# A change to a kernel

A Trainium2 kernel in Tile. Each change is traced through the code before it is run; then its result is given, and at the end why.

## The reference

~~~python
import math
import jax, jax.numpy as jnp
from jax import lax
import numpy as np
D_MODEL = 1024
BATCH = 1
SEQ = 1024
DEPTH = 1
CHUNK = 64
HEAD_DIM = 64
D_A = 384
HEADS_A = D_A // HEAD_DIM
D_B = 256
HEADS_B = D_B // HEAD_DIM
D_C = 384
HEADS_C = D_C // HEAD_DIM
D_MIX = D_A + D_B + D_C
IN_COLS = 2 * D_A + 3 * D_B + 2 * D_C
CONV_A_WIDTH = 31
CONV_B_WIDTH = 3
SG_BLOCK = 128
PEER_HEADS = 8
D_KEY = 256
N_KEYS = 128
N_EXPERTS = N_KEYS * N_KEYS
TOPK = 16
PEER_BLOCK = 128
PLE_DIM = 256
EPS = 1e-6
kernel_name = "hybrid_conv_sgmlp_peer_trunk"
def rmsnorm(x, g):
    xf = x.astype(jnp.float32)
    y = xf * lax.rsqrt(jnp.mean(xf * xf, axis=-1, keepdims=True) + EPS)
    return (y * g.astype(jnp.float32)).astype(x.dtype)
def group_layernorm(x, g, b, heads):
    shp = x.shape
    xf = x.astype(jnp.float32).reshape(shp[:-1] + (heads, shp[-1] // heads))
    m = jnp.mean(xf, axis=-1, keepdims=True)
    var = jnp.mean(jnp.square(xf - m), axis=-1, keepdims=True)
    y = ((xf - m) * lax.rsqrt(var + EPS)).reshape(shp)
    return (y * g.astype(jnp.float32) + b.astype(jnp.float32)).astype(x.dtype)
def causal_dwconv(x, w):
    k = w.shape[0]
    return lax.conv_general_dilated(
        x, w.astype(x.dtype)[:, None, :], window_strides=(1,), padding=[(k - 1, 0)],
        dimension_numbers=("NWC", "WIO", "NWC"), feature_group_count=x.shape[-1])
def conformer_conv(za, conv_w, conv_b, ln_g, ln_b):
    val, gate = jnp.split(za, 2, axis=-1)
    y = val * jax.nn.sigmoid(gate)
    y = causal_dwconv(y, conv_w) + conv_b.astype(y.dtype)
    y = group_layernorm(y, ln_g, ln_b, HEADS_A)
    return jax.nn.silu(y)
def short_gated_conv(zb, conv_w):
    bg, cg, xb = jnp.split(zb, 3, axis=-1)
    return bg * causal_dwconv(cg * xb, conv_w)
def spatial_gating(zc, ln_g, ln_b, w_s, b_s):
    u, v = jnp.split(zc, 2, axis=-1)
    bsz, s, _ = v.shape
    v = group_layernorm(v, ln_g, ln_b, HEADS_C)
    vb = v.reshape(bsz, s // SG_BLOCK, SG_BLOCK, HEADS_C, HEAD_DIM)
    pos = jnp.arange(SG_BLOCK)
    mask = (pos[None, :] // CHUNK) <= (pos[:, None] // CHUNK)
    ws = jnp.where(mask[None], w_s, 0).astype(v.dtype)
    mixed = jnp.einsum("hij,bnjhc->bnihc", ws, vb) + b_s.T.astype(v.dtype)[None, None, :, :, None]
    return u * mixed.reshape(bsz, s, D_C)
def peer(n, w_q, sub_keys, expert_u, expert_v):
    bsz, s, d = n.shape
    t = bsz * s
    nf = n.reshape(t, d)
    q = (nf @ w_q).reshape(t, PEER_HEADS, D_KEY)
    q1, q2 = q[..., : D_KEY // 2], q[..., D_KEY // 2:]
    s1 = jnp.einsum("thd,hkd->thk", q1, sub_keys[:, 0])
    s2 = jnp.einsum("thd,hkd->thk", q2, sub_keys[:, 1])
    v1, i1 = lax.top_k(s1, TOPK)
    v2, i2 = lax.top_k(s2, TOPK)
    cand = (v1[..., :, None] + v2[..., None, :]).reshape(t, PEER_HEADS, TOPK * TOPK)
    vals, ci = lax.top_k(cand, TOPK)
    e1 = jnp.take_along_axis(i1, ci // TOPK, axis=-1)
    e2 = jnp.take_along_axis(i2, ci % TOPK, axis=-1)
    idx = (e1 * N_KEYS + e2).reshape(t, PEER_HEADS * TOPK)
    gates = jax.nn.softmax(vals.astype(jnp.float32), axis=-1).astype(n.dtype)
    gates = gates.reshape(t, PEER_HEADS * TOPK)
    nblk = t // PEER_BLOCK
    def block(args):
        xb, ib, gb = args
        ug = expert_u[ib]
        act = jax.nn.gelu(jnp.einsum("td,tkd->tk", xb, ug)) * gb
        vg = expert_v[ib]
        return jnp.einsum("tk,tkd->td", act, vg)
    out = lax.map(block, (nf.reshape(nblk, PEER_BLOCK, d),
                          idx.reshape(nblk, PEER_BLOCK, PEER_HEADS * TOPK),
                          gates.reshape(nblk, PEER_BLOCK, PEER_HEADS * TOPK)))
    return out.reshape(bsz, s, d)
def setup_inputs(seed: int = 0) -> dict:
    key = jax.random.key(seed)
    ks = jax.random.split(key, 24)
    L, D = DEPTH, D_MODEL
    nrm = lambda k, shp, sc: jax.random.normal(k, shp, jnp.float32) * sc
    gain = lambda k, shp: 1.0 + 0.05 * jax.random.normal(k, shp, jnp.float32)
    return {
        "x": nrm(ks[0], (BATCH, SEQ, D), 1.0),
        "p": nrm(ks[1], (DEPTH, BATCH, SEQ, PLE_DIM), 1.0),
        "g_mix": gain(ks[2], (L, D)),
        "w_in": nrm(ks[3], (L, D, IN_COLS), D ** -0.5),
        "conv_a_w": nrm(ks[4], (L, CONV_A_WIDTH, D_A), CONV_A_WIDTH ** -0.5),
        "conv_a_b": nrm(ks[5], (L, D_A), 0.02),
        "ln_a_g": gain(ks[6], (L, D_A)),
        "ln_a_b": nrm(ks[7], (L, D_A), 0.02),
        "conv_b_w": nrm(ks[8], (L, CONV_B_WIDTH, D_B), CONV_B_WIDTH ** -0.5),
        "ln_c_g": gain(ks[9], (L, D_C)),
        "ln_c_b": nrm(ks[10], (L, D_C), 0.02),
        "w_s": nrm(ks[11], (L, HEADS_C, SG_BLOCK, SG_BLOCK), 0.5 * SG_BLOCK ** -0.5),
        "b_s": gain(ks[12], (L, HEADS_C, SG_BLOCK)),
        "w_out": nrm(ks[13], (L, D_MIX, D), D_MIX ** -0.5),
        "g_ffn": gain(ks[14], (L, D)),
        "w_q": nrm(ks[15], (L, D, PEER_HEADS * D_KEY), D ** -0.5),
        "sub_keys": nrm(ks[16], (L, PEER_HEADS, 2, N_KEYS, D_KEY // 2), (D_KEY // 2) ** -0.5),
        "expert_u": nrm(ks[17], (L, N_EXPERTS, D), D ** -0.5),
        "expert_v": nrm(ks[18], (L, N_EXPERTS, D), 0.1),
        "g_ple": gain(ks[19], (L, D)),
        "w_pe": nrm(ks[20], (L, PLE_DIM, D), PLE_DIM ** -0.5),
        "w_pg": nrm(ks[21], (L, D, D), D ** -0.5),
        "g_final": gain(ks[22], (D,)),
    }
def reference(x, p, g_mix, w_in, conv_a_w, conv_a_b, ln_a_g, ln_a_b, conv_b_w, ln_c_g, ln_c_b,
              w_s, b_s, w_out, g_ffn, w_q, sub_keys, expert_u, expert_v, g_ple, w_pe, w_pg,
              g_final):
    h = x
    for i in range(DEPTH):
        a = rmsnorm(h, g_mix[i])
        z = a @ w_in[i]
        za = z[..., : 2 * D_A]
        zb = z[..., 2 * D_A: 2 * D_A + 3 * D_B]
        zc = z[..., 2 * D_A + 3 * D_B:]
        ya = conformer_conv(za, conv_a_w[i], conv_a_b[i], ln_a_g[i], ln_a_b[i])
        yb = short_gated_conv(zb, conv_b_w[i])
        yc = spatial_gating(zc, ln_c_g[i], ln_c_b[i], w_s[i], b_s[i])
        h = h + jnp.concatenate([ya, yb, yc], axis=-1) @ w_out[i]
        h = h + peer(rmsnorm(h, g_ffn[i]), w_q[i], sub_keys[i], expert_u[i], expert_v[i])
        gate = jax.nn.sigmoid(rmsnorm(h, g_ple[i]) @ w_pg[i])
        h = h + (p[i] @ w_pe[i]) * gate
    return rmsnorm(h, g_final)
_drawn_inputs = setup_inputs
def setup_inputs(seed=0):
    import zlib
    import numpy as np
    out = dict(_drawn_inputs(seed))
    spreads = {}
    factors = {'conv_a_b': 4.803,
     'ln_a_g': 3.258,
     'ln_a_b': 8.0,
     'ln_c_g': 5.779,
     'ln_c_b': 23.134,
     'b_s': 2.678,
     'g_ffn': 6.657,
     'g_ple': 38.203}
    for name, (base, spread) in spreads.items():
        noise = np.random.default_rng([zlib.crc32(name.encode()), seed]).standard_normal(out[name].shape)
        drawn = base * np.exp(spread * noise) if base else spread * noise
        out[name] = __import__('jax').numpy.asarray(drawn.astype(out[name].dtype))
    for name, factor in factors.items():
        out[name] = (out[name] * factor).astype(out[name].dtype)
    return out
~~~

## The kernel

This version passes the check below.

~~~python
from contextlib import ExitStack
import concourse.bass as bass
import concourse.tile as tile
from concourse import mybir
from concourse._compat import with_exitstack
from concourse.masks import make_identity
F32 = mybir.dt.float32
F32R = mybir.dt.float32r
BF = mybir.dt.bfloat16
I32 = mybir.dt.int32
U32 = mybir.dt.uint32
AF = mybir.ActivationFunctionType
OP = mybir.AluOpType
AX = mybir.AxisListType
P = 128
D = 1024
S = 1024
EPS = 1e-6
NEG = -3.4028234663852886e38
NH = 8
K = 16
@with_exitstack
def trunk(ctx: ExitStack, tc: tile.TileContext, x, pT, w_inF, w_inV, chan, ln_c, w_sT, b_s, w_out, g_row,
          w_q, skT, expert_u, expert_uT, expert_v, w_pe, w_pg, out):
    nc = tc.nc
    const = ctx.enter_context(tc.tile_pool(name="const", bufs=1))
    small = ctx.enter_context(tc.tile_pool(name="small", bufs=4))
    pick = ctx.enter_context(tc.tile_pool(name="pick", bufs=3))
    dram = ctx.enter_context(tc.tile_pool(name="dram", bufs=1, space=bass.MemoryType.DRAM))
    def row_const(pool, name, src, i, n):
        t = pool.tile([P, n], F32, name=name)
        nc.sync.dma_start(t, bass.AP(tensor=src.tensor, offset=src.offset + i * n, ap=[[0, P], [1, n]]))
        return t
    ident = const.tile([P, P], F32, name="ident")
    make_identity(nc, ident)
    half = const.tile([P, 8], F32, name="half")
    nc.vector.memset(half, -0.5)
    eps = const.tile([P, 1], F32, name="eps")
    nc.vector.memset(eps, EPS)
    ch = const.tile([P, chan.shape[1]], F32, name="ch")
    nc.sync.dma_start(ch, chan)
    o = 93
    conv_a_b, ln_a_g, ln_a_b = ch[:, o:o + 3], ch[:, o + 3:o + 6], ch[:, o + 6:o + 9]
    conv_b_w = ch[:, o + 9:o + 15]
    g_mix, g_ple = ch[:, o + 15:o + 23], ch[:, o + 23:o + 31]
    g_ffn = row_const(const, "g_ffn", g_row, 0, D)
    rB = const.tile([P, 8], F32, name="rB")
    UAT, GAT, RATE = 6, 6, 3
    MOD, ONV, LNV = 4, 1, 1
    PM, PR, LM, LP = 2, (0,), 4, ()
    FG, BG = 3, 5
    DENSE = (2, 3, 4, 5)
    MIXED = 0
    GATHER = (1, 6, 7)
    UE, WR, PH = 1, 9, [f'wpg0{c}' for c in range(8)]
    NA = len(DENSE)
    TABLE = DENSE + (MIXED,)
    NT = len(TABLE)
    h1d = [dram.tile([P, D], F32, name=f"h1d{t}") for t in range(8)]
    h2d = {t: dram.tile([P, D], F32, name=f"h2d{t}") for t in GATHER}
    nTd = dram.tile([P, 8, NA * P], F32, name="nTd")
    TG = 32
    Wd = {t: dram.tile([P, P // TG, P, TG], F32, name=f"Wd{t}") for t in TABLE}
    fctx = ExitStack()
    work = fctx.enter_context(tc.tile_pool(name="work", bufs=2))
    gath = fctx.enter_context(tc.tile_pool(name="gathF", bufs=FG))
    group = fctx.enter_context(tc.tile_pool(name="group", bufs=1))
    wstream = fctx.enter_context(tc.tile_pool(name="wstream", bufs=2))
    rowp = fctx.enter_context(tc.tile_pool(name="rowp", bufs=2))
    fconst = fctx.enter_context(tc.tile_pool(name="fconst", bufs=1))
    wbp = fctx.enter_context(tc.tile_pool(name="wbp", bufs=2))
    psum = fctx.enter_context(tc.tile_pool(name="psum", bufs=2, space=bass.MemoryType.PSUM))
    identr = fconst.tile([P, P], F32R, name="identr")
    nc.vector.tensor_copy(identr, ident)
    onesr = fconst.tile([P, P], F32R, name="onesr")
    nc.vector.tensor_scalar(onesr, ident, 0.0, 1.0, op0=OP.mult, op1=OP.add)
    niota = fconst.tile([P, P], F32R, name="niota")
    blk = fconst.tile([P, P], F32, name="blk")
    iota = fconst.tile([P, P], F32, name="iota")
    nc.gpsimd.iota(iota, pattern=[[1, P]], base=0, channel_multiplier=0, allow_small_or_imprecise_dtypes=True)
    nc.vector.tensor_scalar(niota, iota, -1.0 / P, None, op0=OP.mult)
    nc.vector.memset(blk, 0.0)
    nc.vector.memset(blk[0:64, 0:64], 1.0 / 64)
    nc.vector.memset(blk[64:128, 64:128], 1.0 / 64)
    iota16 = fconst.tile([P, 2 * K, K], BF, name="iota16")
    nc.gpsimd.iota(iota16, pattern=[[0, 2 * K], [1, K]], base=0, channel_multiplier=0,
                   allow_small_or_imprecise_dtypes=True)
    lnc = fconst.tile([P, 2, 384], F32, name="lnc")
    nc.sync.dma_start(lnc, bass.AP(tensor=ln_c.tensor, offset=ln_c.offset, ap=[[0, P], [384, 2], [1, 384]]))
    wsT = fconst.tile([P, 6, P], F32, name="wsT")
    nc.sync.dma_start(wsT, w_sT)
    nc.vector.memset(wsT[64:128, :, 0:64], 0.0)
    bs = fconst.tile([P, 3, P], F32, name="bs")
    for h in range(2):
        nc.sync.dma_start(bs[h * 64:h * 64 + 64],
                          bass.AP(tensor=b_s.tensor, offset=b_s.offset + h * P, ap=[[0, 64], [2 * P, 3], [1, P]]))
    halo_a = fconst.tile([P, 3, 30], F32, name="halo_a")
    nc.vector.memset(halo_a, 0.0)
    halo_b = fconst.tile([P, 2, 2], F32, name="halo_b")
    nc.vector.memset(halo_b, 0.0)
    def rms(h, junk, tag, r=None):
        ss = small.tile([P, 2], F32, name="ss" + tag)
        nc.scalar.activation(junk, h, AF.Square, accum_out=ss[:, 0:1])
        nc.vector.tensor_scalar(ss[:, 1:2], ss[:, 0:1], 1.0 / D, EPS, op0=OP.mult, op1=OP.add)
        if r is None:
            r = small.tile([P, 1], F32, name="r" + tag)
        nc.gpsimd.tensor_tensor(r, ss[:, 1:2], half[:, 0:1], op=OP.pow)
        return r
    def transpose_rows(dst, src, g=None, tag="mm"):
        for c0 in range(0, 8, 4):
            pt = psum.tile([P, 4, P], F32, name=tag)
            for c in range(4):
                nc.tensor.transpose(pt[:, c], src[:, (c0 + c) * P:(c0 + c + 1) * P], ident)
            if g is None:
                nc.scalar.copy(dst[:, c0:c0 + 4], pt)
            else:
                for c in range(4):
                    nc.scalar.activation(dst[:, c0 + c], pt[:, c], AF.Copy, scale=g[:, c0 + c:c0 + c + 1])
    picks, keys, weights = {}, {}, {}
    def mix_in(t0, nt):
        T = nt * P
        aT = group.tile([P, 8, T], F32, name="aT")
        for t in range(nt):
            a = rowp.tile([P, D], F32, name="a")
            nc.sync.dma_start(a, x[(t0 + t) * P:(t0 + t + 1) * P])
            r = rms(a, rowp.tile([P, D], BF, name="junk1", bufs=1), "1")
            nc.scalar.activation(a, a, AF.Copy, scale=r)
            transpose_rows(aT[:, :, t * P:(t + 1) * P], a, g_mix, tag="z")
        yT = group.tile([P, 8, T], F32, name="yT")
        def zchunks(*js):
            pz = psum.tile([P, 2, T], F32, name="z")
            for i, j in enumerate(js):
                w = wstream.tile([P, 8, P], F32, name="w1", bufs=2)
                nc.sync.dma_start(w, w_inF[j])
                for c in range(8):
                    nc.tensor.matmul(pz[:, i], w[:, c], aT[:, c], start=c == 0, stop=c == 7)
            return [pz[:, i] for i in range(len(js))]
        yas, accs = [], []
        for j in range(3):
            pg, pv = zchunks(3 + j, j)
            sg = work.tile([P, T], F32, name="sg")
            nc.scalar.activation(sg, pg, AF.Sigmoid)
            ya = work.tile([P, 30 + T], F32, name="ya", bufs=3)
            nc.scalar.copy(ya[:, 0:30], halo_a[:, j])
            nc.vector.tensor_mul(ya[:, 30:], pv, sg)
            nc.scalar.copy(halo_a[:, j], ya[:, T:T + 30])
            yas.append(ya)
        for j in range(3):
            acc = work.tile([P, T], F32, name="cacc", bufs=3)
            nc.scalar.activation(acc, yas[j][:, 0:T], AF.Identity, scale=ch[:, j * 31:j * 31 + 1],
                                 bias=conv_a_b[:, j:j + 1])
            accs.append(acc)
        for k in range(1, 31):
            for j in range(3):
                nc.vector.scalar_tensor_tensor(accs[j], yas[j][:, k:k + T], ch[:, j * 31 + k:j * 31 + k + 1],
                                               accs[j], op0=OP.mult, op1=OP.add)
        for j in range(2):
            pc, px = zchunks(8 + j, 10 + j)
            cg = work.tile([P, T], F32, name="sg")
            nc.scalar.copy(cg, pc)
            m = work.tile([P, 2 + T], F32, name="mb")
            nc.scalar.copy(m[:, 0:2], halo_b[:, j])
            nc.vector.tensor_mul(m[:, 2:], px, cg)
            nc.scalar.copy(halo_b[:, j], m[:, T:T + 2])
            acc = work.tile([P, T], F32, name="bacc")
            nc.scalar.activation(acc, m[:, 0:T], AF.Copy, scale=conv_b_w[:, j * 3:j * 3 + 1])
            for k in range(1, 3):
                nc.vector.scalar_tensor_tensor(acc, m[:, k:k + T], conv_b_w[:, j * 3 + k:j * 3 + k + 1], acc,
                                               op0=OP.mult, op1=OP.add)
            pb, = zchunks(6 + j)
            nc.vector.tensor_mul(yT[:, 3 + j], pb, acc)
        vn = group.tile([P, nt, 384], F32, name="vn")
        for s in range(3):
            wv = wstream.tile([P, 8, P], F32, name="w1", bufs=2)
            nc.sync.dma_start(wv, w_inV[s])
            for t in range(nt):
                pv = psum.tile([P, 2, 64], F32, name="z")
                for c in range(8):
                    nc.tensor.matmul(pv, aT[:, c, t * P:(t + 1) * P], wv[:, c], start=c == 0, stop=c == 7)
                nc.scalar.copy(vn[:, t, s * P:s * P + P], pv.rearrange("p h c -> p (h c)"))
        for t in range(nt):
            st = small.tile([P, 4, 6], F32, name="st")
            vc = vn[:, t].rearrange("p (h c) -> p h c", h=6)
            nc.vector.tensor_reduce(st[:, 0], vc, axis=AX.X, op=OP.add)
            nc.vector.tensor_scalar(st[:, 1], st[:, 0], 1.0 / 64, None, op0=OP.mult)
            nc.vector.tensor_sub(vc, vc, st[:, 1, :, None].to_broadcast([P, 6, 64]))
            sq = work.tile([P, 6, 64], F32, name="vsq", bufs=1)
            nc.scalar.activation(sq, vc, AF.Square)
            nc.vector.tensor_reduce(st[:, 2], sq, axis=AX.X, op=OP.add)
            nc.vector.tensor_scalar(st[:, 3], st[:, 2], 1.0 / 64, EPS, op0=OP.mult, op1=OP.add)
            rv = small.tile([P, 6], F32, name="rv")
            nc.gpsimd.tensor_tensor(rv, st[:, 3], half[:, 0:6], op=OP.pow)
            nc.vector.tensor_mul(vc, vc, rv[:, :, None].to_broadcast([P, 6, 64]))
            nc.vector.tensor_mul(vn[:, t], vn[:, t], lnc[:, 0])
            nc.vector.tensor_add(vn[:, t], vn[:, t], lnc[:, 1])
        for js in ((0, 1), (2,)):
            for j, pu in zip(js, zchunks(*[12 + j for j in js])):
                u = work.tile([P, nt, P], F32, name="sg")
                nc.scalar.copy(u.rearrange("p a b -> p (a b)"), pu)
                pm = psum.tile([P, nt, P], F32, name="z")
                for t in range(nt):
                    for h in range(2):
                        hh = 2 * j + h
                        nc.tensor.matmul(pm[h * 64:h * 64 + 64, t], vn[:, t, hh * 64:hh * 64 + 64], wsT[:, hh],
                                         start=True, stop=True)
                mx = work.tile([P, nt, P], F32, name="bacc")
                nc.vector.tensor_add(mx, pm, bs[:, j:j + 1].to_broadcast([P, nt, P]))
                nc.vector.tensor_mul(yT[:, 5 + j].rearrange("p (a b) -> p a b", a=nt), mx, u)
        for j in range(3):
            acc = accs[j]
            pm = psum.tile([P, 2, T], F32, name="z")
            nc.tensor.matmul(pm[:, 0], blk, acc, start=True, stop=True)
            xc = work.tile([P, T], F32, name="xc")
            nc.vector.tensor_sub(xc, acc, pm[:, 0])
            sq = work.tile([P, T], F32, name="csq")
            nc.scalar.activation(sq, xc, AF.Square)
            nc.tensor.matmul(pm[:, 1], blk, sq, start=True, stop=True)
            rs = work.tile([P, T], F32, name="csq")
            nc.scalar.activation(rs, pm[:, 1], AF.Sqrt, bias=eps)
            nc.vector.reciprocal(rs, rs)
            nc.vector.tensor_mul(xc, xc, rs)
            nc.scalar.activation(yT[:, j], xc, AF.Silu, bias=ln_a_b[:, j:j + 1], scale=ln_a_g[:, j:j + 1])
        return yT
    def mix_out(t0, nt, yT):
        T = nt * P
        nT = group.tile([P, 8, T], F32, name="nT")
        hs = rowp.tile([P, nt, D], F32, name="h", bufs=1)
        nc.sync.dma_start(hs, x[t0 * P:(t0 + nt) * P].rearrange("(t p) d -> p t d", p=P))
        for s in range(8):
            w = wstream.tile([P, 8, P], F32, name="wo", bufs=2)
            nc.sync.dma_start(w, w_out[s])
            po = psum.tile([P, nt, P], F32, name="mm")
            for t in range(nt):
                for c in range(8):
                    nc.tensor.matmul(po[:, t], yT[:, c, t * P:(t + 1) * P], w[:, c], start=c == 0, stop=c == 7)
            h = hs[:, :, s * P:s * P + P]
            nc.vector.tensor_add(h, po, h)
            fill()
        for t in range(nt):
            h = hs[:, t]
            nc.sync.dma_start(h1d[t0 + t], h)
            r = rms(h, rowp.tile([P, D], BF, name="junk2", bufs=1), "2", rB[:, t0 + t:t0 + t + 1])
            nc.vector.scalar_tensor_tensor(h, h, r, g_ffn, op0=OP.mult, op1=OP.mult)
            transpose_rows(nT[:, :, t * P:(t + 1) * P], h)
        if t0 in DENSE:
            a0 = DENSE.index(t0) * P
            nc.sync.dma_start(nTd[:, :, a0:a0 + T], nT)
        return nT
    def choose(t0, nt, nT):
        T = nt * P
        top = []
        for t in range(nt):
            tv = work.tile([P, 2, NH, K], F32, name="tv")
            ti = work.tile([P, 2, NH, K], U32, name="ti")
            top.append((tv, ti))
        for h in range(NH):
            pq = psum.tile([P, 2, T], F32, name="mm")
            sk = wstream.tile([P, 2, P], F32, name="sk", bufs=2)
            nc.sync.dma_start(sk, skT[:, 2 * h:2 * h + 2])
            for side in range(2):
                w = wstream.tile([P, 8, P], F32, name="w3", bufs=2)
                nc.sync.dma_start(w, w_q[2 * h + side])
                for c in range(8):
                    nc.tensor.matmul(pq[:, side], w[:, c], nT[:, c], start=c == 0, stop=c == 7)
            q = work.tile([P, 2, T], F32, name="q", bufs=1)
            nc.scalar.copy(q, pq)
            ps = psum.tile([P, nt, 2, P], F32, name="mm")
            s = work.tile([P, nt, 2, P], F32, name="s")
            for t in range(nt):
                for side in range(2):
                    nc.tensor.matmul(ps[:, t, side], q[:, side, t * P:(t + 1) * P], sk[:, side],
                                     start=True, stop=True)
            nc.scalar.copy(s, ps)
            for t in range(nt):
                tv, ti = top[t]
                for side in range(2):
                    top16(tv[:, side, h], ti[:, side, h], s[:, t, side])
            fill()
        for t in range(nt):
            picks[t0 + t] = select(t0 + t, *top[t])
    filler, last, n_gt = [], [], [0]
    def fill():
        for _ in range(RATE):
            while filler:
                if next(filler[0], None) is None:
                    filler.pop(0)
                    continue
                break
    def top16(v, i, s):
        nc.vector.max(v[:, 0:8], s)
        nc.vector.max_index(i[:, 0:8], v[:, 0:8], s)
        s2 = work.tile([P, s.shape[1]], F32, name="s2", bufs=4)
        nc.vector.match_replace(s2, v[:, 0:8], s, NEG)
        nc.vector.max(v[:, 8:16], s2)
        nc.vector.max_index(i[:, 8:16], v[:, 8:16], s2)
    def select(t, tv, ti):
        cand = work.tile([P, NH, 80], F32, name="cand", bufs=1)
        v1, v2 = tv[:, 0], tv[:, 1]
        nc.vector.tensor_add(cand[:, :, 0:16], v1[:, :, 0:1].to_broadcast([P, NH, 16]), v2)
        nc.vector.tensor_add(cand[:, :, 16:72].rearrange("p h (i j) -> p h i j", i=7),
                             v1[:, :, 1:8, None].to_broadcast([P, NH, 7, 8]),
                             v2[:, :, None, 0:8].to_broadcast([P, NH, 7, 8]))
        nc.vector.tensor_add(cand[:, :, 72:80], v1[:, :, 8:16], v2[:, :, 0:1].to_broadcast([P, NH, 8]))
        vals = work.tile([P, NH, K], F32, name="vals")
        pos = work.tile([P, NH, K], U32, name="pos")
        for h in range(NH):
            top16(vals[:, h], pos[:, h], cand[:, h])
        f = work.tile([P, 5, NH * K], BF, name="pf")
        p_ = pos.rearrange("p h k -> p (h k)")
        sh = work.tile([P, NH * K], U32, name="sh")
        nc.vector.tensor_scalar(sh, p_, 3, None, op0=OP.logical_shift_right)
        nc.vector.tensor_copy(f[:, 0], p_)
        nc.vector.tensor_scalar(f[:, 1], sh, -1.0, 0.0, op0=OP.add, op1=OP.max)
        nc.vector.scalar_tensor_tensor(f[:, 1], f[:, 0], -64.0, f[:, 1], op0=OP.add, op1=OP.max)
        ib = work.tile([P, 2, NH * K], BF, name="ib")
        nc.vector.tensor_copy(ib[:, 0], f[:, 1])
        nc.vector.tensor_scalar(f[:, 2], f[:, 1], 8.0, 8.0, op0=OP.mult, op1=OP.add)
        nc.vector.scalar_tensor_tensor(f[:, 2], f[:, 1], 64.0, f[:, 2], op0=OP.add, op1=OP.min)
        nc.vector.tensor_scalar(f[:, 3], f[:, 1], 0.0, 8.0, op0=OP.is_equal, op1=OP.mult)
        nc.vector.tensor_sub(f[:, 4], f[:, 0], f[:, 2])
        nc.vector.tensor_add(ib[:, 1], f[:, 4], f[:, 3])
        tb = work.tile([P, 2, NH, K], BF, name="tb")
        nc.vector.tensor_copy(tb, ti)
        own = work if t in GATHER else wbp
        e = own.tile([P, 2, NH * K], F32, name="e", bufs=2 if t in GATHER else 3)
        for side in range(2):
            for h0 in range(0, NH, 2):
                n = 2 * K
                c0 = h0 * K
                oh = work.tile([P, n, K], BF, name="oh", bufs=4)
                nc.vector.tensor_tensor(oh, iota16, ib[:, side, c0:c0 + n, None].to_broadcast([P, n, K]),
                                        op=OP.is_equal)
                oh4 = oh.rearrange("p (h k) i -> p h k i", h=2)
                nc.vector.tensor_tensor(oh4, oh4, tb[:, side, h0:h0 + 2, None, :].to_broadcast([P, 2, K, K]),
                                        op=OP.mult)
                for w in (8, 4, 2):
                    nc.vector.tensor_add(oh[:, :, 0:w], oh[:, :, 0:w], oh[:, :, w:2 * w])
                nc.vector.tensor_add(e[:, side, c0:c0 + n], oh[:, :, 0], oh[:, :, 1])
        own = wbp if t in DENSE else pick
        gate = own.tile([P, NH, K], F32, name="gate")
        nc.vector.tensor_sub(gate, vals, vals[:, :, 0:1].to_broadcast([P, NH, K]))
        nc.scalar.activation(gate, gate, AF.Exp)
        gs = small.tile([P, 2, NH], F32, name="gs")
        nc.vector.tensor_reduce(gs[:, 0], gate, axis=AX.X, op=OP.add)
        nc.vector.reciprocal(gs[:, 1], gs[:, 0])
        nc.vector.tensor_mul(gate, gate, gs[:, 1, :, None].to_broadcast([P, NH, K]))
        gate = gate.rearrange("p h k -> p (h k)")
        keys[t] = e
        if t in DENSE:
            return None, gate
        idx = pick.tile([P, NH * K], I32, name="idx")
        nc.vector.scalar_tensor_tensor(idx, e[:, 0], 128.0, e[:, 1], op0=OP.mult, op1=OP.add)
        return idx, gate
    def gate_table(t):
        e, gate = keys[t], weights.get(t, picks[t][1])
        er = wbp.tile([P, P], F32R, name="er", bufs=1)
        nc.scalar.copy(er, e[:, 0])
        gT = wbp.tile([P, P], F32, name="gT", bufs=1)
        eT = wbp.tile([P, 2, P], F32, name="eT", bufs=1)
        pe = psum.tile([P, 4, P], F32, name="gt")
        nc.tensor.transpose(pe[:, 0], gate, ident)
        for side in range(2):
            nc.tensor.transpose(pe[:, 1 + side], e[:, side], ident)
        nc.scalar.copy(gT, pe[:, 0])
        nc.scalar.copy(eT, pe[:, 1:3])
        for g in range(P // TG):
            st = wbp.tile([P, P, TG], F32, name="st")
            for q in range(0, TG, 4):
                c = g * TG + q
                n_gt[0] += 1
                late = len(last) and n_gt[0] % 2
                oh1 = wbp.tile([P, 4, P], F32, name="oh1", bufs=3)
                if (n_gt[0] % LM in LP) if len(last) > 1 else (n_gt[0] % PM in PR):
                    for k in range(4):
                        nc.gpsimd.tensor_scalar(oh1[:, k], iota, eT[:, 0, c + k:c + k + 1], gT[:, c + k:c + k + 1],
                                                op0=OP.is_equal, op1=OP.mult)
                else:
                    px = psum.tile([P, 4, P], F32, name="z" if late else "gx")
                    nc.tensor.matmul(px, er, identr[:, c:c + 4, None].to_broadcast([P, 4, P]), start=True, stop=False)
                    nc.tensor.matmul(px, onesr, niota[:, None, :].to_broadcast([P, 4, P]), start=False, stop=True)
                    nc.vector.scalar_tensor_tensor(oh1, px, 0.0, gT[:, c:c + 4, None].to_broadcast([P, 4, P]),
                                                   op0=OP.is_equal, op1=OP.mult)
                oh2 = wbp.tile([P, 4, P], F32, name="oh2", bufs=3)
                if n_gt[0] % MOD < (LNV if len(last) > 1 else ONV):
                    nc.vector.tensor_tensor(oh2, iota[:, None, :].to_broadcast([P, 4, P]),
                                            eT[:, 1, c:c + 4, None].to_broadcast([P, 4, P]), op=OP.is_equal)
                else:
                    for k in range(4):
                        nc.scalar.activation(oh2[:, k], iota, AF.Square, scale=-1.0, bias=eT[:, 1, c + k:c + k + 1])
                    nc.scalar.activation(oh2, oh2, AF.Relu, bias=1.0, scale=-1.0)
                pw = psum.tile([P, 4, P], F32, name="mm" if late and len(last) > 1 else "gt")
                for k in range(4):
                    nc.tensor.matmul(pw[:, k], oh2[:, k], oh1[:, k], start=True, stop=True)
                nc.scalar.copy(st[:, :, q:q + 4].rearrange("p e t -> p t e"), pw)
                if q % 8:
                    yield True
            nc.sync.dma_start(Wd[t][:, g], st)
    def dense():
        T = NA * P
        NG = 4
        nT = []
        nh = dhold.tile([P, 8, T], F32R, name="nh", bufs=1)
        nl = dhold.tile([P, 8, T], F32R, name="nl", bufs=1)
        for c in range(8):
            raw = da.tile([P, T], F32, name="ah" if c % 2 else "al")
            nc.sync.dma_start(raw, nTd[:, c])
            nc.scalar.copy(nh[:, c], raw)
            nc.vector.tensor_sub(nl[:, c], raw, nh[:, c].bitcast(F32))
        vraw, a_s, ws, ms = {}, {}, {}, {}
        def u_stage(b):
            if b % NG == 0:
                w = dw.tile([P, T // TG, NG, TG], F32, name="w")
                for i, t in enumerate(DENSE):
                    nc.sync.dma_start(w[:, i * (P // TG):(i + 1) * (P // TG)], Wd[t][:, :, b:b + NG])
                ws[b // NG] = w
                wm = dm.tile([P, P // TG, NG, TG], F32, name="wm")
                nc.sync.dma_start(wm, Wd[MIXED][:, :, b:b + NG])
                wm = wm.rearrange("p g n t -> p n g t")
                mh = dm.tile([P, NG, P], F32R, name="mh")
                mh_ = mh.rearrange("p n (g t) -> p n g t", t=TG)
                nc.scalar.copy(mh_, wm)
                ml = dm.tile([P, NG, P], F32R, name="ml")
                nc.vector.tensor_sub(ml.rearrange("p n (g t) -> p n g t", t=TG), wm, mh_.bitcast(F32))
                ms[b // NG] = mh, ml
            u = du.tile([P, 8, P], F32, name="u")
            nc.sync.dma_start(u, expert_uT[b])
            uh = du.tile([P, 8, P], F32R, name="uh")
            nc.scalar.copy(uh, u)
            ul = du.tile([P, 8, P], F32R, name="ul")
            nc.gpsimd.tensor_tensor(ul, u, uh.bitcast(F32), op=OP.subtract)
            v = dv.tile([P, D], F32, name="v")
            nc.sync.dma_start(v, expert_v[b * P:(b + 1) * P])
            for s in range(2):
                vh = dv.tile([P, 512], F32R, name="vh", bufs=NG * 2 + 1)
                nc.scalar.copy(vh, v[:, s * 512:s * 512 + 512])
                vl = dv.tile([P, 512], F32R, name="vl", bufs=NG * 2 + 1)
                nc.gpsimd.tensor_tensor(vl, v[:, s * 512:s * 512 + 512], vh.bitcast(F32), op=OP.subtract)
                vraw[b, s] = vh, vl
            ph = psum.tile([P, T], F32, name="z")
            for c in range(8):
                nc.tensor.matmul(ph, uh[:, c], nh[:, c], start=c == 0, stop=False)
                nc.tensor.matmul(ph, uh[:, c], nl[:, c], start=False, stop=False)
                nc.tensor.matmul(ph, ul[:, c], nh[:, c], start=False, stop=c == 7)
            nc.scalar.activation(ph, ph, AF.Gelu_apprx_tanh)
            wv = ws[b // NG][:, :, b % NG]
            nc.vector.tensor_mul(ph.rearrange("p (g t) -> p g t", t=TG), ph.rearrange("p (g t) -> p g t", t=TG), wv)
            ah = da.tile([P, T], F32R, name="ah")
            nc.scalar.copy(ah, ph)
            al = da.tile([P, T], F32R, name="al")
            nc.vector.tensor_sub(al, ph, ah.bitcast(F32))
            a_s[b] = ah, al
        def v_stage(g):
            order = [(s, t) for s in range(2) for t in range(NT)]
            if g == P // NG - 1:
                order.sort(key=lambda st: st[1])
            for s, t in order:
                po = psum.tile([P, 512], F32, name="mm")
                for i in range(NG):
                    b = g * NG + i
                    ah, al = a_s[b] if t < NA else [m[:, i] for m in ms[g]]
                    vh, vl = vraw[b, s]
                    c = slice(t * P, (t + 1) * P) if t < NA else slice(0, P)
                    nc.tensor.matmul(po, ah[:, c], vh, start=i == 0, stop=False)
                    nc.tensor.matmul(po, ah[:, c], vl, start=False, stop=False)
                    nc.tensor.matmul(po, al[:, c], vh, start=False, stop=i == NG - 1)
                o_ = accA[:, t, s * 512:s * 512 + 512]
                nc.vector.tensor_add(o_, po, o_)
        NB = P
        for b in range(NG):
            u_stage(b)
        for g in range(NB // NG):
            if g + 1 < NB // NG:
                u_stage(NG * (g + 1))
            v_stage(g)
            if g + 1 < NB // NG:
                for i in range(1, NG):
                    u_stage(NG * (g + 1) + i)
    KB = 32
    acts, ns = {}, {}
    def u_step(t, b, front=False):
        idx, gate = picks[t]
        if (t, front) not in ns:
            h = gath.tile([P, D], F32, name="hrow", bufs=1)
            nc.sync.dma_start(h, h1d[t])
            n = h if front else psumG.tile([P, D], F32, name="nP")
            nc.vector.scalar_tensor_tensor(n, h, rB[:, t:t + 1], g_ffn, op0=OP.mult, op1=OP.mult)
            ns[t, front] = n
        dots = small.tile([P, KB], F32, name="dots", bufs=2)
        for k in range(b * KB, (b + 1) * KB):
            ug = gath.tile([P, D], F32, name="g")
            nc.gpsimd.indirect_dma_start(out=ug, out_offset=None, in_=expert_u,
                                         in_offset=bass.IndirectOffsetOnAxis(ap=idx[:, k:k + 1], axis=0))
            nc.vector.scalar_tensor_tensor(ug, ug, 1.0, ns[t, front], op0=OP.mult, op1=OP.mult,
                                           accum_out=dots[:, k - b * KB:k - b * KB + 1])
        if t == MIXED:
            if b == 0:
                weights[t] = pick.tile([P, P], F32, name="wm", bufs=1)
            act = weights[t][:, b * KB:(b + 1) * KB]
        else:
            act = small.tile([P, KB], F32, name="act", bufs=4)
        nc.scalar.activation(act, dots, AF.Gelu_apprx_tanh)
        nc.vector.tensor_mul(act, act, gate[:, b * KB:(b + 1) * KB])
        acts[t, b] = act
    def experts(tiles):
        steps = [(t, b) for t in tiles for b in range(P // KB)]
        accs = {}
        def v_step(t, b):
            idx, gate = picks[t]
            if b == 0:
                h = gath.tile([P, D], F32, name="hrow", bufs=1)
                nc.sync.dma_start(h, h1d[t])
                acc = psumG.tile([P, D], F32, name="accP")
                nc.scalar.copy(acc, h)
                accs[t] = acc
            acc, act = accs[t], acts.pop((t, b))
            for k in range(KB):
                vg = gath.tile([P, D], F32, name="g")
                kk = b * KB + k
                nc.gpsimd.indirect_dma_start(out=vg, out_offset=None, in_=expert_v,
                                             in_offset=bass.IndirectOffsetOnAxis(ap=idx[:, kk:kk + 1], axis=0))
                nc.vector.scalar_tensor_tensor(acc, vg, act[:, k:k + 1], acc, op0=OP.mult, op1=OP.add)
            if b == P // KB - 1:
                h = gath.tile([P, D], F32, name="hrow", bufs=1)
                nc.scalar.copy(h, acc)
                if t == GATHER[-1]:
                    return h
                nc.sync.dma_start(h2d[t], h)
        prev = None
        for st in steps:
            if st not in acts:
                u_step(*st)
            if prev is not None:
                v_step(*prev)
            prev = st
        return v_step(*prev)
    def back_in(t, h):
        a = bk.tile([P, D], F32, name="a")
        r = rms(h, a, "1")
        nc.scalar.activation(a, h, AF.Copy, scale=r)
        hi = bk.tile([P, 8, P], F32R, name="nTh")
        lo = bk.tile([P, 8, P], F32R, name="nTl")
        for c0 in range(0, 8, 4):
            pt = psum.tile([P, 4, P], F32, name="z")
            for c in range(4):
                nc.tensor.transpose(pt[:, c], a[:, (c0 + c) * P:(c0 + c + 1) * P], ident)
            nc.scalar.copy(hi[:, c0:c0 + 4], pt)
            nc.vector.tensor_sub(lo[:, c0:c0 + 4], pt, hi[:, c0:c0 + 4].bitcast(F32))
        return hi, lo
    def back_out(t, h, nT):
        pr = bk.tile([P, 2, P], F32, name="pT")
        nc.sync.dma_start(pr, pT[:, :, t * P:(t + 1) * P])
        ph = bk.tile([P, 2, P], F32R, name="pTh")
        nc.scalar.copy(ph, pr)
        pl = bk.tile([P, 2, P], F32R, name="pTl")
        nc.gpsimd.tensor_tensor(pl, pr, ph.bitcast(F32), op=OP.subtract)
        def product(s, a, w):
            po = psum.tile([P, 512], F32, name="mm")
            n = len(w[0])
            for c in range(n):
                for i, (x_, y_) in enumerate(((0, 0), (1, 0), (0, 1))):
                    nc.tensor.matmul(po, a[x_][:, c], w[s][c][y_], start=c == i == 0, stop=c == n - 1 and i == 2)
            return po
        for s in range(2):
            pg = product(s, nT, wpg)
            sg = bk.tile([P, 512], F32, name="sg")
            nc.scalar.activation(sg, pg, AF.Sigmoid)
            pe = product(s, (ph, pl), wpe)
            nc.vector.tensor_mul(sg, pe, sg)
            hs = h[:, s * 512:s * 512 + 512]
            nc.vector.tensor_add(hs, hs, sg)
        o_ = bk.tile([P, D], F32, name="o", bufs=1)
        r = rms(h, o_, "2")
        nc.vector.scalar_tensor_tensor(o_, h, r, g_final, op0=OP.mult, op1=OP.mult)
        nc.sync.dma_start(out[t * P:(t + 1) * P], o_)
    for t0, nt in ((0, 2), (2, 2), (4, 2), (6, 2)):
        yT = mix_in(t0, nt)
        if t0 == 6:
            last.append(0)
        choose(t0, nt, mix_out(t0, nt, yT))
        if t0 == UAT:
            for b in range(P // KB):
                u_step(MIXED, b, True)
        filler.extend(gate_table(t0 + t) for t in range(nt) if t0 + t in DENSE)
        if t0 == GAT:
            filler.append(gate_table(MIXED))
    last.append(0)
    while filler:
        fill()
    for b in range(UE):
        u_step(GATHER[0], b, True)
    fctx.close()
    psumG = ctx.enter_context(tc.tile_pool(name="psumG", bufs=1, space=bass.MemoryType.PSUM, reuse_waits="tile"))
    psum = ctx.enter_context(tc.tile_pool(name="psum2", bufs=2, space=bass.MemoryType.PSUM, reuse_waits="tile"))
    hold = ctx.enter_context(tc.tile_pool(name="hold", bufs=1, reuse_waits="tile"))
    gath = ctx.enter_context(tc.tile_pool(name="gath", bufs=BG, reuse_waits="tile"))
    accA = hold.tile([P, NT, D], F32, name="accA")
    for i, t in enumerate(TABLE):
        nc.sync.dma_start(accA[:, i], h1d[t])
    dctx = ExitStack()
    dhold = dctx.enter_context(tc.tile_pool(name="dhold", bufs=1, reuse_waits="tile"))
    du = dctx.enter_context(tc.tile_pool(name="du", bufs=2, reuse_waits="tile"))
    dw = dctx.enter_context(tc.tile_pool(name="dw", bufs=2, reuse_waits="tile"))
    da = dctx.enter_context(tc.tile_pool(name="da", bufs=5, reuse_waits="tile"))
    dv = dctx.enter_context(tc.tile_pool(name="dv", bufs=2, reuse_waits="tile"))
    dm = dctx.enter_context(tc.tile_pool(name="dm", bufs=2, reuse_waits="tile"))
    dense()
    dctx.close()
    h_last = experts(GATHER)
    bk = ctx.enter_context(tc.tile_pool(name="bk", bufs=2, reuse_waits="tile"))
    def back_weight(name, src, g=None):
        raw = bk.tile([P, 512], F32, name="wr", bufs=WR)
        nc.sync.dma_start(raw, src)
        lo = bk.tile([P, 512], F32R, name=name + "l", bufs=1)
        hi = bk.tile([P, 512], F32R, name=name + "h", bufs=1)
        if g is None:
            nc.scalar.copy(hi, raw)
            nc.gpsimd.tensor_tensor(lo, raw, hi.bitcast(F32), op=OP.subtract)
        else:
            if name in PH:
                nc.gpsimd.tensor_scalar(hi, raw, g, None, op0=OP.mult)
            else:
                nc.scalar.activation(hi, raw, AF.Copy, scale=g)
            nc.vector.scalar_tensor_tensor(lo, raw, g, hi.bitcast(F32), op0=OP.mult, op1=OP.subtract)
        return hi, lo
    wpg = [[back_weight(f"wpg{s}{c}", w_pg[s, :, c], g_ple[:, c:c + 1]) for c in range(8)] for s in range(2)]
    wpe = [[back_weight(f"wpe{s}{c}", w_pe[:, c, s * 512:s * 512 + 512]) for c in range(2)] for s in range(2)]
    g_final = row_const(bk, "g_final", g_row, 1, D)
    prev = None
    for t in TABLE + GATHER:
        if t in TABLE:
            h = accA[:, TABLE.index(t)]
        elif t == GATHER[-1]:
            h = h_last
        else:
            h = bk.tile([P, D], F32, name="hb")
            nc.sync.dma_start(h, h2d[t])
        nT = back_in(t, h)
        if prev:
            back_out(*prev)
        prev = t, h, nT
    back_out(*prev)
def kernel(x, p, g_mix, w_in, conv_a_w, conv_a_b, ln_a_g, ln_a_b, conv_b_w, ln_c_g, ln_c_b, w_s, b_s, w_out,
           g_ffn, w_q, sub_keys, expert_u, expert_v, g_ple, w_pe, w_pg, g_final):
    import numpy as np
    import concourse.bacc as bacc
    from concourse.bass_utils import run_bass_kernel_spmd
    def col(a, n):
        a = a.reshape(-1, n, P)
        return a.transpose(2, 1, 0).reshape(P, -1)
    wi = w_in[0].reshape(8, P, 2304)
    arrays = {
        "x": x[0],
        "pT": p[0, 0].T.reshape(2, P, S).transpose(1, 0, 2),
        "w_inF": wi[:, :, :1920].reshape(8, P, 15, P).transpose(2, 1, 0, 3),
        "w_inV": wi[:, :, 1920:].reshape(8, P, 3, P).transpose(2, 1, 0, 3),
        "chan": np.concatenate([col(conv_a_w[0], 3), col(conv_a_b[0], 3), col(ln_a_g[0], 3), col(ln_a_b[0], 3),
                                col(conv_b_w[0], 2), col(g_mix[0], 8), col(g_ple[0], 8)], axis=1),
        "ln_c": np.stack([ln_c_g[0], ln_c_b[0]]),
        "w_sT": w_s[0].transpose(2, 0, 1),
        "b_s": b_s[0],
        "w_out": w_out[0].reshape(8, P, 8, P).transpose(2, 1, 0, 3),
        "g_row": np.stack([g_ffn[0], g_final]),
        "w_q": w_q[0].reshape(8, P, 16, P).transpose(2, 1, 0, 3),
        "skT": sub_keys[0].transpose(3, 0, 1, 2).reshape(P, 16, P),
        "expert_u": expert_u[0],
        "expert_uT": expert_u[0].reshape(P, P, 8, P).transpose(0, 3, 2, 1),
        "expert_v": expert_v[0],
        "w_pe": w_pe[0].reshape(2, P, D).transpose(1, 0, 2),
        "w_pg": w_pg[0].reshape(8, P, 2, 512).transpose(2, 1, 0, 3),
    }
    arrays = {k: np.ascontiguousarray(v) for k, v in arrays.items()}
    nc = bacc.Bacc("TRN2", target_bir_lowering=False, num_devices=1)
    args = [nc.dram_tensor(k, a.shape, mybir.dt.from_np(a.dtype), kind="ExternalInput").ap()
            for k, a in arrays.items()]
    out = nc.dram_tensor("out", (S, D), F32, kind="ExternalOutput").ap()
    with tile.TileContext(nc, schedule_with_timeline_sim=True) as tc:
        trunk(tc, *args, out)
    r = run_bass_kernel_spmd(nc, [arrays], core_ids=[0])
    return r.results[0]["out"].reshape(1, S, D)
~~~

## The check

Each version is built for the chip and then run in the instruction-level simulator with its race detector on. The run must end, and the outputs must be finite and agree with the reference within bounds. A version can fail by a data race, a semaphore race, a deadlock, NaN or inf, wrong values, a read of memory that it has not written, or a refusal by the build. The simulator fills memory that was never written with NaN and refuses most reads of bytes that still belong to an earlier tile. Tile gives a tile its slot at its first write; tiles of one tag take their slots in the order in which the code first writes them, while other ready work may be reordered; a deadlock over slots is found when the kernel is built.

## Change 1, to the kernel above

~~~diff
--- before.py
+++ after.py
@@ -52,7 +52,7 @@
     DENSE = (2, 3, 4, 5)
     MIXED = 0
     GATHER = (1, 6, 7)
-    UE, WR, PH = 1, 9, [f'wpg0{c}' for c in range(8)]
+    UE, WR, PH = 1, 9, [f'wpg0{c}' for c in (2,3,5,7)]
     NA = len(DENSE)
     TABLE = DENSE + (MIXED,)
     NT = len(TABLE)
@@ -622,7 +622,7 @@
                 nc.scalar.activation(hi, raw, AF.Copy, scale=g)
             nc.vector.scalar_tensor_tensor(lo, raw, g, hi.bitcast(F32), op0=OP.mult, op1=OP.subtract)
         return hi, lo
-    wpg = [[back_weight(f"wpg{s}{c}", w_pg[s, :, c], g_ple[:, c:c + 1]) for c in range(8)] for s in range(2)]
+    wpg = [[back_weight(f"wpg{s}{c}", w_pg[s, :, c], g_ple[:, c:c + 1]) for c in (2,3,5,7)] for s in range(2)]
     wpe = [[back_weight(f"wpe{s}{c}", w_pe[:, c, s * 512:s * 512 + 512]) for c in range(2)] for s in range(2)]
     g_final = row_const(bk, "g_final", g_row, 1, D)
     prev = None
~~~

### Trace

1. Hunk 1 alters `PH` from the names `wpg00`..`wpg07` to `wpg02`, `wpg03`, `wpg05`, `wpg07`. It selects which engine writes `hi` in `back_weight`. Hunk 2 alters the inner comprehension of `wpg` from `range(8)` to `(2,3,5,7)`: each `wpg[s]` now has four entries instead of eight. Tags touched: `wr` (9 slots), `wpg{s}{c}l` and `wpg{s}{c}h` (one slot each), all in pool `bk`.

2. Hunk 1, engine choice. For a name in `PH`, `nc.gpsimd.tensor_scalar(hi, raw, g, None, op0=OP.mult)` runs; otherwise `nc.scalar.activation(hi, raw, AF.Copy, scale=g)`. Operands: `hi` F32R in SBUF, `raw` F32 in SBUF, `g` a [P,1] slice of `ch` in SBUF. GpSimd has no PSUM operand here. With hunk 2 the calls for s=0 use c in 2, 3, 5, 7, so all four names are in `PH`; for s=1 the names are `wpg12` and so on, none in `PH`, and the scalar path runs. Both paths existed before for these names. This hunk closes: `hi` is written before `scalar_tensor_tensor(lo, ...)` reads it.

3. Hunk 2, build trips. s=0: c=2 loads `w_pg[0, :, 2]` with `g_ple[:, 2:3]`, then c=3, c=5, c=7. s=1 the same. Eight tiles pairs are made in place of sixteen. The source and the gain slice share c, so each single weight is right for its chunk. Indices stay at or below 7, inside `w_pg` of shape [2, P, 8, 512].

4. Slots. `raw` uses tag `wr` with 9 slots; now 8 + 4 = 12 writes, against 16 + 4 = 20 before. A reuse waits on the readers of the earlier tile in its slot, which are the `hi` and `lo` instructions, and those depend on nothing later. Space falls by 8 pairs of 2 x 2048 bytes per partition, 32 KiB. No deadlock or space refusal arises from this.

5. Use. `back_out` calls `product(s, nT, wpg)`. Inside, `n = len(w[0])`. Formerly 8; now 4. The loop is `for c in range(n)` with `a[x_][:, c]` and `w[s][c][y_]`. Does the index c still name the same contraction chunk on both sides?
   - c=0: `a` supplies `nT` chunk 0, features 0..127; `w[s][0]` is the weight of chunk 2, features 256..383.
   - c=1: chunk 1 against weight chunk 3.
   - c=2: chunk 2 against weight chunk 5.
   - c=3, last: chunk 3 against weight chunk 7.
   No index error occurs, since the bound is the list length. Chunks 4 to 7 of `nT` are never used.

6. Accumulation flags. `start=c == i == 0` is true for c=0, i=0 only; `stop=c == n - 1 and i == 2` is true at c=3, i=2. The group is 12 matmuls, begun and closed properly in one bank ([P,512] F32 is 2048 bytes). So PSUM is written in full and the result is finite. For `wpe`, `len(w[0])` is 2 with `(ph, pl)` of two chunks: unchanged.

7. Unread data. `hi` and `lo` from `back_in` are wholly written for 8 chunks; chunks 4 to 7 are written and unread by `product`, which leaves only releases. No read of an unwritten byte arises: every `w[s][c]` listed was written by `back_weight`. Ordering of the reads follows from tile dependencies, which Tile tracks; no manual semaphore is present.

8. Size of the error. The reference forms `rmsnorm(h, g_ple[i]) @ w_pg[i]` over 1024 features. The kernel now forms a sum over 512 mismatched features. `g_ple` carries factor 38.203, and `w_pg` has scale 1024^-0.5 = 1/32, so a true logit has spread near 38, and the kernel's logit about 27, essentially independent of it. The sigmoid is near 0 or 1, so about half the gates flip. The gate multiplies `p @ w_pe`, whose entries have spread about 1, and this is added to `h`. Could `h` be so large that this is hidden? `h` holds x at spread 1, the mixing output and the expert output; 128 experts with gates summing to 1 per head, `expert_v` at 0.1, and `g_ffn` scaled by 6.657 making activations of several units. That puts the expert sum at order one (eight heads, activations of a few units, 0.1 each), and the mixing output at a few units. An error of order one in about half the elements is a sizeable fraction of the output after the final norm, far beyond rounding.

9. Finiteness: sigmoid saturates without inf, and `rms` divides by nothing near zero. So no NaN appears.

10. Ranking: no build, slot or ordering fault was found. The sole fault is the lost and mispaired contraction in `product`, certain on every schedule and affecting all eight row tiles. The forecast is finite but wrong values.

Verdict before the run: it gives wrong values (chance of passing: 2 in 100).

### Result

The version gave wrong values.

~~~text
output 0 (1, 1024, 1024): relative error 2.264e-01 (under 2e-2 is asked for); farthest at (0, 309, 75): 2.880704641342163 for 1.0503648519515991
~~~

## Trying a fix

Step 5 found this fault: `product` pairs chunks 0 to 3 of `nT` with weights 2, 3, 5, 7, hence the relative error 2.264e-01 against 2e-2. The `wpg` comprehension set it off and must again supply all eight weights in order; `PH` alone keeps the engine split.

~~~diff
--- before.py
+++ after.py
@@ -623,5 +623,5 @@
             nc.vector.scalar_tensor_tensor(lo, raw, g, hi.bitcast(F32), op0=OP.mult, op1=OP.subtract)
         return hi, lo
-    wpg = [[back_weight(f"wpg{s}{c}", w_pg[s, :, c], g_ple[:, c:c + 1]) for c in (2,3,5,7)] for s in range(2)]
+    wpg = [[back_weight(f"wpg{s}{c}", w_pg[s, :, c], g_ple[:, c:c + 1]) for c in range(8)] for s in range(2)]
     wpe = [[back_weight(f"wpe{s}{c}", w_pe[:, c, s * 512:s * 512 + 512]) for c in range(2)] for s in range(2)]
     g_final = row_const(bk, "g_final", g_row, 1, D)
~~~

With `range(8)`, list position equals chunk number and `product` contracts all 1024 features. The space returns to that of the passing kernel: sixteen `hi` and `lo` pairs and nine `wr` slots. The new point is that `wpg00`, `wpg01`, `wpg04` and `wpg06` get `hi` from the scalar path, which `wpg10` to `wpg17` already used. `lo` subtracts whatever `hi` holds, so a rounding difference is compensated. Only an unexpected ordering effect remains as a risk, and it is small. Chance of passing: 97 in 100.

The patched version passed the check.

The pass confirms that a full, ordered `wpg` list gives correct values with the shortened `PH`; the patched version was not run on a chip. The patch cures the fault and gives up only the four-chunk list, keeping the engine choice. That choice passed only together with the full list. Changing the index in `product` alone would be no cure, since four weights per half would still be missing.

## Why change 1 failed

The deciding rule comes from the code: `product` takes its bound from the length of the list and its pairing from the position in it, so `wpg[s]` must hold every chunk in order. Before the change `range(8)` guaranteed both. The flags and the tile dependencies guard the group and its order, not which features meet. A chip would compute the same wrong product, as the instructions encode it (not run); the simulator only reveals it.

The trace in hindsight. Step 5 decided it. Recounted, steps 4, 6 and 8 hold: 12 matmuls per group, 12 against 20 `wr` writes, 32 KiB freed, logit spreads of 38.2 and about 27. Step 8 rested on estimates of the mixing and expert outputs ("a few units", "order one"); the first run settles its question whether `h` hides the error, since the error is over ten times the bound. With an error near 0.7 per element that likely puts the spread of `h` near 3. Step 9's finiteness also held. The patched version passed with `PH` still shortened, so the engine choice that step 2 cleared was not a second fault.

To carry over. When a change shortens or reorders a list of weight tiles, check whether the consumer takes its loop bound from the length of that list or its other operand's index from the position in it, because the contraction can then be silently truncated or mispaired.
